# A change to a kernel

A Trainium2 kernel in raw Bass. Each change is traced through the code before it is run; then its result is given, and at the end why.

## The inputs

From the reference program:

~~~python
D_MODEL = 1024
BATCH = 1
SEQ = 256
DEPTH = 2
N_MIXERS = 4
N_HEADS = 8
HEAD_DIM = D_MODEL // N_HEADS
ROPE_THETA = 10000.0
Q_BLOCK = 128
HG_CHUNK = 64
DA_HALF = HEAD_DIM // 2
NSA_GROUPS = 2
NSA_HPG = N_HEADS // NSA_GROUPS
CMP_BLOCK = 32
CMP_STRIDE = 16
SLC_BLOCK = 64
SLC_TOPK = 16
WINDOW = 512
NSA_Q_BLOCK = 64
D_FF = 2816
N_EXPERTS = 8
TOP_K = 2
D_FF_EXPERT = 3584
MOE_BLOCK = 128
LN_EPS = 1e-5
NEG = -1e30
FORCE = 1e9
DEEPNORM_ALPHA = (2 * DEPTH) ** 0.25
DEEPNORM_BETA = (8 * DEPTH) ** -0.25
N_A_LAYERS = DEPTH // 2
N_B_LAYERS = DEPTH - N_A_LAYERS
CONV_WIDTH = 31
N_HEADS_2 = 16
HEAD_DIM_2 = D_MODEL // N_HEADS_2
D_FF_2 = 4 * D_MODEL
D_PLE = 256
EPS = 1e-6
NEG_BIG = -1e30
_drawn_inputs = setup_inputs
def setup_inputs(seed=0):
    out = dict(first_inputs(seed))
    for name, value in second_inputs(seed + 1).items():
        if name != "x":
            out[name + "_2"] = value
    return out
def setup_inputs(seed=0):
    import zlib
    import numpy as np
    out = dict(_drawn_inputs(seed))
    spreads = {}
    factors = {'hg_lb': 8.0,
     'hg_norm_g': 8.0,
     'da_norm_g': 8.0,
     'mix_norm_2': 3.388,
     'conv_b_pw1_2': 8.0,
     'conv_b_dw_2': 4.07,
     'conv_ln_g_2': 3.149,
     'conv_ln_b_2': 8.0,
     'conv_b_pw2_2': 2.697,
     'kv_norm_2': 6.17,
     'ple_norm_2': 8.0}
    for name, (base, spread) in spreads.items():
        noise = np.random.default_rng([zlib.crc32(name.encode()), seed]).standard_normal(out[name].shape)
        drawn = base * np.exp(spread * noise) if base else spread * noise
        out[name] = __import__('jax').numpy.asarray(drawn.astype(out[name].dtype))
    for name, factor in factors.items():
        out[name] = (out[name] * factor).astype(out[name].dtype)
    return out
~~~

## The kernel

This version passes the check below. Parts that the changes do not touch are left out, as marked.

~~~python
import math
from contextlib import ExitStack
import numpy as np
import concourse.bass as bass
from concourse import mybir
P = 128
D = 1024
SEQ = 256
NB = SEQ // P
KT = D // P
NH = 8
DEPTH = 2
# ... lines 13 to 15 left out
NE = 8
NH2, HD2 = 16, 64
D_PLE = 256
CONV = 31
# ... lines 20 to 22 left out
NEG = -1e30
# ... lines 24 to 27 left out
MAX_EXTRA = SEQ * 2 // (P + 1)
# ... lines 29 to 33 left out
AX = mybir.AxisListType
C_ID, C_AID, C_CAUS = 0, P, 2 * P
C_COS = C_CAUS + 2 * P
C_SIN = C_COS + NB * 32
C_IOTA = C_SIN + NB * 32
C_KEY = C_IOTA + P
C_EVAL = C_KEY + NE
C_ONES = C_EVAL + NE
C_END = C_ONES + P
# ... lines 43 to 47 left out
H_MASK, H_LEV, H_TRI, H_END = 0, NL * P, 16 * P, 17 * P
# ... lines 49 to 51 left out
def constant_table():
# ... lines 53 to 70 left out
    hg = np.concatenate(mask + lev, 1).astype(np.float32)
    c[:, C_CAUS + P:C_CAUS + 2 * P] = np.where(t <= u, 0.0, NEG)
    inv = (10000.0 ** (-np.arange(32, dtype=np.float32) / 32)).astype(np.float32)
    ang = (np.arange(SEQ, dtype=np.float32)[:, None] * inv[None, :]).astype(np.float32)
# ... lines 75 to 81 stand in the diff
    return c, hg
def head_rows():
    return np.zeros((1, 1), np.float32)
class Plan:
# ... lines 86 to 102 left out
    def use(self, chunk, part, told=None):
# ... lines 104 to 142 left out
def _program(nc, t, ctx):
    def sb(name, shape, dt=F32):
        return ctx.enter_context(nc.sbuf_tensor(name, shape, dt))
    def sem(name):
        return ctx.enter_context(nc.semaphore(name))
    acc = ctx.enter_context(nc.psum_tensor("acc", [P, 4, W], F32))
    up = ctx.enter_context(nc.psum_tensor("up", [P, 2, W], F32))
    tp = ctx.enter_context(nc.psum_tensor("tp", [P, 2, W], F32))
    raw = sb("raw", [P, RAW, CH // 2])
    ring = raw[:, 0:2 * RING, :].rearrange("p (c a) n -> p c (a n)", a=2)
    cst = sb("cst", [P, C_END])
    h = sb("h", [P, NB, D])
    xT = sb("xT", [P, 2, KT, SEQ], F32R)
    xTh, xTl = xT[:, 0], xT[:, 1]
# ... lines 157 to 161 left out
    wh = sb("wh", [P, SPLITS, CH // 2], F32R)
    wl = sb("wl", [P, SPLITS, CH // 2], F32R)
    hTh = sb("hTh", [P, 2, W], F32R)
    hTl = sb("hTl", [P, 2, W], F32R)
    arena = sb("arena", [P, 5, 2 * D])
    pe_parts = sb("pe_parts", [P, 2, W], F32R)
    vecs = sb("vecs", [P, 10, KT])
    cols, rowcols = vecs[:, 0:7, :], vecs[:, 7:10, :]
# ... lines 170 to 176 stand in the diff
    sc = sb("sc", [P, NB, 8])
    ss = sb("ss", [P, NB, NH])
    rs = sb("rs", [P, NB, NH])
    lam = sb("lam", [P, 4 * 64 + 8])
    gn = sb("gn", [P, P])
    att = sb("att", [P, 4, 8])
    LN_BIAS, RMS_BIAS = att[:, 0, 6:7], att[:, 0, 7:8]
    few_rows = sb("few_rows", [P, 16 * NB * NE])
    rt = few_rows[:, :].rearrange("p (i b n) -> p i b n", i=16, b=NB)
    ex = lam[:, 0:8 * NE].rearrange("p (i n) -> p i n", i=8)
    slot = sb("slot", [P, NB, NE + MAX_EXTRA])
    gate = sb("gate", [P, NB, NE + MAX_EXTRA])
# ... lines 189 to 193 left out
    few = ncT
    bf = sb("bf", [P, NH2])
    ident = cst[:, C_ID:C_ID + P]
    aident = cst[:, C_AID:C_AID + P]
    ones = cst[:, C_ONES:C_ONES + P]
    tri = big[:, H_TRI:H_TRI + P]
    iota = cst[:, C_IOTA:C_IOTA + P]
# ... lines 201 to 229 left out
    xgh, xgl = xTh[:, :, 0:P], xTl[:, :, 0:P]
# ... lines 231 to 235 left out
    token_no = lam[:, 262:262 + NB]
    yeh, yel = xTh[:, :, P:2 * P], xTl[:, :, P:2 * P]
    pick = arena[:, 2, 0:2 * P].rearrange("p (b n) -> p b n", b=NB)
    give = arena[:, 2, 2 * P:4 * P].rearrange("p (b n) -> p b n", b=NB)
    pickT = hTl[:, 1, 0:2 * P]
# ... lines 241 to 295 left out
    T_moe = pl.take_turns(4)
# ... lines 297 to 305 left out
        def at(per, plus):
            n = first * per + plus
            return n if isinstance(reg, int) else reg * per + n
# ... lines 309 to 321 left out
    after = []
# ... lines 323 to 366 left out
    s_turned_in = sem("s_turned_in")
    s_vecs = sem("s_vecs")
# ... lines 369 to 372 left out
    s_pe, s_pw, s_pT, s_pTe, s_pp, s_ppe, s_pk, s_pr = (
        sem(n) for n in ("ple_in", "ple_weights", "ple_turned", "ple_copied", "ple_product", "ple_out", "ple_kept", "ple_rows"))
    s_qz = sem("s_qz")
    s_ncz = sem("s_ncz")
# ... lines 377 to 385 left out
    d_ch = sem("d_ch")
# ... lines 387 to 389 left out
        sem(n) for n in ("hg_decay", "hg_exp", "hg_scaled", "hg_scores", "hg_masked", "hg_out", "hg_square", "hg_gated"))
    at_S, at_sm, at_e, at_w, at_T, at_Te, at_O, at_sq, at_og = (
        sem(n) for n in ("at_scores", "at_masked", "at_exp", "at_weights", "at_turned", "at_copied", "at_out",
                         "at_square", "at_kept"))
    s_hn = sem("s_hn")
    s_hid_hi, s_hid = sem("hidden_high"), sem("hidden_low")
# ... lines 396 to 402 stand in the diff
    cv_diag, cv_tap, cv_sum = sem("conv_diagonals"), sem("conv_taps"), sem("conv_sums")
    f_L, f_T, f_A, f_D, f_C, f_CT, f_ct = (
        sem(n) for n in ("f_logits", "f_turned", "f_act", "f_vec", "f_sum", "f_sumT", "f_sumT_sb"))
    s_wh, s_wl = sem("s_wh"), sem("s_wl")
    hg_lev = sem("hg_lev")
    hg_x = sem("hg_x")
# ... lines 409 to 414 stand in the diff
    s_y = sem("s_y")
    s_kept = sem("rows_kept")
    s_over = sem("s_over")
# ... lines 418 to 421 left out
    def hidden(u, tile, tokens=slice(0, SEQ)):
        if u == 7:
            return [a[:, tile, tokens] for a in (xTh, xTl)]
        at = tile % 2 * SEQ
# ... lines 426 to 444 left out
    def _(sp):
# ... lines 446 to 501 left out
        def load_half(at, t_, p, w, k, cols_, n, waits=True):
# ... lines 503 to 541 left out
        for i, d in enumerate(after):
# ... lines 543 to 549 left out
            for u in range(8):
                cols_chunk(d["c_f"] + 2 * u, t["ffn_w1_2"][i], u * W)
                rows_chunk(d["c_f"] + 2 * u + 1, t["ffn_w2_2"][i], u * W, 4)
                if u == 3:
                    if i == 0:
                        sp.wait_ge(cv_dw, 1)
                        sp.wait_ge(cv_tap, CONV * len(CV_PE))
# ... lines 557 to 569 left out
    def _(pool):
# ... lines 571 to 581 left out
        with nc.allow_non_contiguous_dma(reason="small parameters"):
# ... lines 583 to 594 left out
            nc.gpsimd.memset(ncT[:, :], 0.0).then_inc(s_ncz, 1)
            pool.wait_ge(s_ncz, 1)
            pool.wait_ge(hg_og, NH * NB)
            clear_halves(0)
            for i, s in enumerate(((t["ln_g"][0, 1], t["ln_b"][0, 1]), (t["ln_g"][1, 0], t["ln_b"][1, 0]),
# ... lines 600 to 604 left out
                if i == 1:
                    pool.wait_ge(at_og, NH * NB)
                    for x, a in enumerate((t["mix_norm_2"][0], t["mix_norm_2"][1], t["kv_norm_2"], t["ffn_norm_2"][0],
                                           t["ffn_norm_2"][1], t["ple_norm_2"][0], t["ple_norm_2"][1], t["conv_b_dw_2"][0],
                                           t["conv_ln_g_2"][0], t["conv_ln_b_2"][0])):
                        pool.dma_start(vec_rows[x * KT:(x + 1) * KT, :], a.rearrange("(k p) -> k p", p=P)).then_inc(s_rowform, 16)
                    pool.dma_start(wdw_rows, t["conv_w_dw_2"][0]).then_inc(s_rowform, 16)
            chain = 0
            def link(ins):
                nonlocal chain
                chain += 1
                ins.then_inc(p_ch, 1)
                pool.wait_ge(p_ch, chain)
# ... lines 618 to 620 left out
                link(nc.gpsimd.tensor_tensor(out, a[..., 0:1], a[..., 1:2], ALU.add))
            for b in range(NB):
                pool.wait_ge(s_norm, N_LN2 + b + 1)
                pool.dma_start(kept[b * P:(b + 1) * P, :], h[:, b, :]).then_inc(s_kept, 16)
# ... lines 625 to 631 stand in the diff
            for e in range(1, NE):
                link(nc.gpsimd.tensor_tensor(rank[:, e:e + 1], rank[:, e - 1:e], over[:, e:e + 1], ALU.add))
            link(nc.gpsimd.tensor_copy(extra[:, 1 + MAX_EXTRA:2 + MAX_EXTRA], rank[:, NE - 1:NE]))
            link(nc.gpsimd.tensor_copy(extra[:, 0:1], cst[:, C_EVAL + LAST:C_EVAL + NE]))
            for j in range(MAX_EXTRA):
                oh, wk = ex[:, 2, :], rt[:, 12]
                ohw = oh.unsqueeze(1).broadcast_to([P, NB, NE])
                link(nc.gpsimd.tensor_scalar(oh, rank, float(j + 1), None, ALU.is_equal))
                link(nc.gpsimd.tensor_tensor(oh, oh, over, ALU.mult))
                link(nc.gpsimd.tensor_tensor(ex[:, 3, :], oh, cst[:, C_EVAL:C_EVAL + NE], ALU.mult))
# ... lines 642 to 648 stand in the diff
            pool.sem_inc(s_rd, 1)
            def fetch(at):
                pool.wait_ge(moe["row_f"], at(1, 0))
# ... lines 652 to 662 left out
            pool.wait_ge(s_ppe, 8)
# ... lines 664 to 671 left out
    def _(act):
        f = nc.scalar.activation
        chain = 0
        def link(ins):
            nonlocal chain
            chain += 1
            ins.then_inc(a_ch, 1)
            act.wait_ge(a_ch, chain)
        def copy_turn(t_, out, in_):
            act.wait_ge(s_T, t_ + 1)
            f(out, in_, ACT.Copy).then_inc(s_Te, 1)
        warmed = 0
        def warm_up(func, **kw):
            nonlocal warmed
            f(warm[warmed % NB], ident[:, 0:1], func, **kw)
            warmed += 1
        nsplit, last_split = 0, before_moe
        def split(n=1):
            nonlocal nsplit
            for _ in range(n):
# ... lines 692 to 695 left out
                if q == 0:
                    act.wait_ge(s_first, 16)
                    f(wh[:, 0, 0:D], raw_half(0)[:, 0:D], ACT.Copy).then_inc(s_qh, 1)
                    act.wait_ge(s_second, 16)
                    f(wh[:, 0, D:2 * D], raw_half(0)[:, D:2 * D], ACT.Copy).then_inc(s_hi, 1)
# ... lines 701 to 707 left out
                f(wh[:, q % SPLITS, :], raw_half(q), ACT.Copy).then_inc(s_hi, 1)
                nsplit += 1
        def turn_hi(tt, out, in_, **kw):
            act.wait_ge(s_T, tt + 1)
            f(out, in_, ACT.Copy, **kw).then_inc(s_Th, 1)
        def to_channels(t0, gain=None, order=BLOCKS, places=range(2 * NB), hi=xTh):
            for x in places:
# ... lines 715 to 717 left out
                src = bank_of(tt).rearrange("p (k n) -> p k n", k=4)
# ... lines 719 to 728 left out
        def step_copy_halves(tt, chunk, b, scale=1.0):
            act.wait_ge(s_T, tt + 1)
            src = tp[:, tt % 2, :].rearrange("p (k n) -> p k n", k=4)
# ... lines 732 to 744 left out
        def layer_norms(turned=None, between=None, gain=None, bias=LN_BIAS):
# ... lines 746 to 760 left out
        def ple_out(n):
            act.wait_ge(s_pp, n + 1)
            f(p_out[:, n % 4 * W:(n % 4 + 1) * W], (acc[:, 0, :], acc[:, 1, :], up[:, 1, :], acc[:, 0, :])[n] if n < 4 else acc[:, n - 4, :],
              ACT.Copy).then_inc(s_ppe, 1)
# ... lines 765 to 782 left out
        for i, c in enumerate(HG_CHUNKS):
# ... lines 784 to 801 left out
            if i == 6:
                act.wait_ge(s_lbA, 1 + NB)
                f(lf_first[0], lf[:, :, 0:HALF], ACT.Copy).then_inc(hg_fh, 1)
# ... lines 805 to 814 left out
            if i == 3:
                act.wait_ge(s_big, 16)
                for b in range(NB):
                    f(lev[b][:, :, :], big[:, H_LEV + (1 - b) * P:H_LEV + (1 - b) * P + 2 * W].rearrange("p (a n) -> p a n", a=2),
                      ACT.Copy).then_inc(hg_lev, 1)
        act.wait_ge(s_lbA, 1 + 2 * NB)
        act.wait_ge(s_up, g_hg + 8 * NB)
        for n in range(NH * NB + 3):
            if n == 1:
                f(lfh[:, :, HALF:W], lf[:, :, HALF:W], ACT.Copy).then_inc(hg_fh, 1)
            elif 2 <= n < 2 + NB:
                f(lfh[:, n - 2, W:D], lf[:, n - 2, W:D], ACT.Copy).then_inc(hg_fh, 1)
# ... lines 827 to 830 left out
            if 3 <= n < NH * NB + 3:
# ... lines 832 to 834 left out
                if b == 0:
                    f(hgX, hg_cross, ACT.Copy).then_inc(hg_x, 1)
# ... lines 837 to 843 left out
        def mlp(g0, ts, gate, width, down_halves, scale=None, after_turns=None, by_block=False):
# ... lines 845 to 865 left out
        for w, w_hi in ((wr, wrh), (wf, wfh)):
            f(w_hi[:, :, :], w[:, :, :], ACT.Copy).then_inc(s_wh, 1)
        mlp(g_ff, t_ff, ACT.Silu, HALF, 1, by_block=True)
# ... lines 869 to 872 left out
        for c in range(6):
# ... lines 874 to 880 left out
            if c == 1:
                act.wait_ge(s_cst, 16)
                for part, src in ((ident_r, ident), (mask_r, causal[:, P:2 * P])):
                    f(part, src, ACT.Copy).then_inc(at_mask, 1)
# ... lines 885 to 894 left out
        for n in range(NA + 3):
            if n < NA:
                exps(n, n % NB, 0, pair_bank(n), 4)
            if 1 <= n <= NA:
# ... lines 899 to 901 left out
                f(half[:, m % 2, 0:w], tp[:, m % 2, 0:w], ACT.Copy).then_inc(at_Te, 1)
# ... lines 903 to 907 left out
        warm_up(ACT.Sqrt)
# ... lines 909 to 911 left out
        for i in range(DEPTH):
            f(half[:, i, :], up[:, i, :], ACT.Copy).then_inc(s_pTe, 1)
        split(1)
        to_channels(T_dao)
        split(2)
# ... lines 917 to 935 stand in the diff
            if x >= SPLITS:
                freed_by, n = (("up", t_), ("used", 3 * t_ - 1), ("down", t_ - 1), ("used", 3 * t_), ("gate", t_ + 1),
                               ("used", 3 * t_ + 1))[p]
                if x < 2 * SPLITS + 1 and isinstance(at(1, 0), int):
                    freed_by, n = {3: ("used", 1), 4: ("gate", 1), 5: ("used", 2), 6: ("up", 1)}[x]
                act.wait_ge(moe[freed_by], at({"used": 3 * EU}.get(freed_by, EU), n) if x >= FIRST else n)
            f(wh[:, x % SPLITS, :], raw[:, x % RAW, :], ACT.Copy).then_inc(moe["hi"], 1)
        def gathered(at, q):
            act.wait_ge(moe["gath"], at(2, q + 1))
            f(xgh[:, 4 * q:4 * q + 4, :], acc[:, 2 + q, :].rearrange("p (k n) -> p k n", k=4), ACT.Copy).then_inc(moe["xgh"], 1)
        def turned_hidden(at, t_):
            act.wait_ge(moe["T"], at(EU, t_))
            f(hTh[:, 0, :], tp[:, 0, :], ACT.Copy).then_inc(moe["Th"], 1)
        def gate_act(at, t_):
            act.wait_ge(moe["gate"], at(EU, t_ + 1))
            wait_count(act, moe["st"], at(EU, t_))
            f(half[:, 0, :], up[:, 0, :], ACT.Silu).then_inc(moe["act"], 1)
        def expert_out(at):
            act.wait_ge(moe["down"], at(EU, EU))
            f(yeh, acc[:, 0:2, :].rearrange("p a (k n) -> p (a k) n", n=P), ACT.Copy, scale=gs[:, 0:1]).then_inc(moe["yeh"], 1)
        def expert(at, before, following):
            for t_ in range(1, EU + 1):
# ... lines 958 to 970 left out
                if t_ == 3 and before is None:
                    f(y, h[:, :, :], ACT.Copy, scale=ALPHA).then_inc(s_y, 1)
                if t_ == 5:
                    act.wait_ge(moe["turned"], at(1, 1))
                    f(pickT, tp[:, 1, 0:2 * P], ACT.Copy)
                    f(gs[:, :], tp[:, 1, 2 * P:2 * P + 1], ACT.Copy).then_inc(moe["pickT"], 1)
                if down:
                    split_half(at, t_, 5)
                for q in range(2):
                    if t_ == EU - 1 and following is not None:
                        if q == 0:
                            act.wait_ge(moe["up"], at(EU, EU))
                        gathered(following, q)
# ... lines 984 to 991 stand in the diff
        split_half(start, 0, 3)
        gate_act(start, 0)
        for p in range(2):
            split_half(start, 1, p)
# ... lines 996 to 1012 left out
        act.wait_ge(s_vecs, 2)
# ... lines 1014 to 1023 left out
        def conv_sum(i):
            k = CV_PE[i]
            act.wait_ge(cv_tap, CONV * (i + 1))
            f(cT[:, k, :], acc[:, i, 0:SEQ], ACT.Identity, bias=rowcols[:, 0, k:k + 1]).then_inc(cv_sum, 1)
        def diagonals(xs):
            for x in xs:
# ... lines 1030 to 1033 left out
                f(diag[:, x % DIAGS, :], ident, ACT.Copy, scale=wdw[:, CV_PE[x // CONV], x % CONV:x % CONV + 1]).then_inc(cv_diag, 1)
        for c in range(4):
# ... lines 1036 to 1041 left out
            for b in range(NB):
# ... lines 1043 to 1045 left out
                f(half[:, b, HALF:W], half[:, b, HALF:W], ACT.Sigmoid).then_inc(s_act, 1)
# ... lines 1047 to 1057 left out
        for x, (b, q) in enumerate(COLUMNS):
# ... lines 1059 to 1067 left out
                f(xTh[:, 4 * q:4 * q + 4, b * P:(b + 1) * P], stage[:, tt % 2, :].rearrange("p (k n) -> p k n", k=4),
                  ACT.Copy).then_inc(s_Th, 1)
        split(2)
        for i, d in enumerate(after):
            if i == 1:
                to_channels(d["T_q"], 2, COLUMNS, range(2, 4))
                mean_squares(H_Q)
                row_roots(H_Q)
                split(1)
# ... lines 1077 to 1082 stand in the diff
                        for b in range(NB):
                            tt = d["t_kv"][NB * (c - 1) + b]
                            act.wait_ge(s_T, tt + 1)
                            for z in kz:
                                ins = f(z[:, 4 * (c - 1):4 * c, b * P:(b + 1) * P],
                                        tp[:, tt % 2, :].rearrange("p (k n) -> p k n", k=4), ACT.Copy)
# ... lines 1089 to 1099 left out
                f(ncT[0:NH2, :], acc[0:NH2, 1, 0:SEQ], ACT.Copy, scale=-1.0).then_inc(f_ct, 1)
# ... lines 1101 to 1114 left out
                for n in range(NA + 2):
                    if n < NA:
                        exps(n, n % NB, NA, at_s[:, n % 2], 2)
                    if 1 <= n <= NA:
# ... lines 1119 to 1121 left out
                        f(half[:, m % 2, 0:w], tp[:, m % 2, 0:w], ACT.Copy).then_inc(at_Te, 1)
# ... lines 1123 to 1136 left out
            def squared(u, x):
# ... lines 1138 to 1141 left out
                f(hidden_pair(u, x)[0], stage[:, x, :], ACT.Copy).then_inc(s_hid_hi, 1)
# ... lines 1143 to 1172 left out
            for c in range(2):
# ... lines 1174 to 1178 left out
                for b in range(NB):
                    if c == 0 and b == 1:
                        split()
                    if i == 1 and c == 1 and b == 1:
                        for n in range(2):
                            act.wait_ge(s_up, d["g_p"] + 4 + n)
                            cols_ = slice(n * HALF, (n + 1) * HALF)
                            f(half[:, b, cols_], (up[:, b, 0:HALF], acc[:, 0, 0:HALF])[n], ACT.Sigmoid, scale=row_scale[b]).then_inc(s_act, 1)
# ... lines 1187 to 1208 left out
    def _(dve):
        V = nc.vector
        chain = 0
        def link(ins):
            nonlocal chain
            chain += 1
            ins.then_inc(d_ch, 1)
            dve.wait_ge(d_ch, chain)
# ... lines 1217 to 1258 left out
        def layer_norm(src, a0=None, turned=None, between=None, gain=None, halves=False):
# ... lines 1260 to 1305 left out
        turned = 0
# ... lines 1307 to 1337 left out
        def scaled(n):
# ... lines 1339 to 1348 left out
            over = lambda x, levels: x[:, j, at].unsqueeze(1).broadcast_to([P, levels, P])
# ... lines 1350 to 1353 left out
        for i, c in enumerate(HG_CHUNKS):
            if i < 7:
                split()
            for b in range(NB):
# ... lines 1358 to 1362 left out
                st = stage[:, g % 2, :]
# ... lines 1364 to 1377 left out
                else:
                    V.tensor_tensor(o[:, b, (c - 6) * W:(c - 5) * W].rearrange("p (j n) -> p j n", n=P),
                                    hf.rearrange("p (j n) -> p j n", n=P),
                                    gn[:, :].unsqueeze(1).broadcast_to([P, 4, P]), ALU.mult).then_inc(s_st, 1)
                last_turn[g % 2] = t_hg[s] if t_hg[s] is not None else last_turn[g % 2]
            e3 = lb_cols
            if i == 2:
# ... lines 1385 to 1389 left out
                V.tensor_tensor(lb_diag, ident.unsqueeze(1).broadcast_to([P, KT, P]),
                                e3[:, 3, :].unsqueeze(2).broadcast_to([P, KT, P]), ALU.mult).then_inc(lb_D, 1)
            if i < 7:
                split()
            if i == 0:
# ... lines 1395 to 1399 left out
                V.tensor_tensor(e3[:, 0:3, :], e3[:, 0:3, :], e3[:, 3:4, :].broadcast_to([P, 3, KT]), ALU.subtract).then_inc(s_lbD, 1)
            elif i == 3:
                dve.wait_ge(lb_P, 1)
                link(V.tensor_scalar(omlb, lb, -1.0, 1.0, ALU.mult, ALU.add))
                dve.sem_inc(s_lbD, 1)
            elif i == 6:
                dve.wait_ge(hg_fh, 1)
                V.tensor_tensor(lf_first[1], lf[:, :, 0:HALF], lf_first[0].bitcast(F32), ALU.subtract).then_inc(hg_fl, 1)
        for n in range(NH * NB + 3):
            if 1 <= n < 2 + NB:
                dve.wait_ge(hg_fh, n + 1)
                at = (slice(0, NB), slice(HALF, W)) if n == 1 else (n - 2, slice(W, D))
                V.tensor_tensor(lfl[:, at[0], at[1]], lf[:, at[0], at[1]], lfh[:, at[0], at[1]].bitcast(F32),
                                ALU.subtract).then_inc(hg_fl, 1)
# ... lines 1414 to 1433 left out
        def head_norms(k):
            dve.wait_ge(s_hn, k + 1)
            link(V.reciprocal(rs[:, :, :], rs[:, :, :]))
            for b in range(NB):
                ob = o[:, b, :].rearrange("p (j n) -> p j n", n=P)
                V.tensor_tensor(ob, ob, rs[:, b, :].unsqueeze(2).broadcast_to([P, NH, P]), ALU.mult).then_inc(s_norm, 1)
# ... lines 1440 to 1443 left out
        layer_norm(accb, A_HG, turned=T_ff, between=split)
# ... lines 1445 to 1479 left out
        dve.sem_inc(s_lbD, 1)
# ... lines 1481 to 1483 left out
        for w, w_hi, w_lo in ((wr, wrh, wrl), (wf, wfh, wfl)):
            V.tensor_tensor(w_lo[:, :, :], w[:, :, :], w_hi[:, :, :].bitcast(F32), ALU.subtract).then_inc(s_wl, 1)
        mlp(g_ff, t_ff, HALF, HALF, 1, by_block=True)
        layer_norm(accb, A_FF, turned=T_da)
        tmp = flat(half[:, :, :]).rearrange("p (i u n) -> p i u n", i=4, u=8)
        def da_maximum(n):
            w = P * (n % NB + 1)
            dve.wait_ge(at_S, n + 1)
            V.tensor_reduce(att[:, n % 4, 0:2], pair_bank(n)[:, :, 0:w], AX.X, ALU.max, negate=True).then_inc(at_sm, 1)
        dve.wait_ge(s_cst, 16)
        for s in range(12):
            g, c, b = g_da + s, s // NB, s % NB
            if s == 1:
                split(1)
            if b == 0 and s > 0:
                split()
# ... lines 1500 to 1505 stand in the diff
                link(V.tensor_scalar(nlam, lam[:, 258:259], -LAM_INIT, None, ALU.add))
            if s == 11:
                da_maximum(0)
            dve.wait_ge(s_up, g + 1)
            src = up[:, g % 2, :]
            if c < 4:
                if s >= 2:
                    dve.wait_ge(s_T, t_da[s - 2] + 1)
                x = src.rearrange("p (u m n) -> p u m n", m=2, n=32)
# ... lines 1515 to 1520 left out
                dve.sem_inc(da_rotated, 1)
                V.tensor_tensor(dst[:, :, 0, :], tmp[:, 0], tmp[:, 1], ALU.subtract)
                link(V.tensor_tensor(dst[:, :, 1, :], tmp[:, 2], tmp[:, 3], ALU.add))
                dve.sem_inc(s_st, 1)
            else:
                V.tensor_copy(v[:, b, (c - 4) * W:(c - 3) * W], src).then_inc(s_st, 1)
# ... lines 1527 to 1540 left out
        def maxima(n, w, masked):
            behind(masked)
            V.tensor_reduce(att[:, n % 2, 0:2], at_s[:, n % 2, :, 0:w], AX.X, ALU.max, negate=True).then_inc(at_sm, 1)
# ... lines 1544 to 1565 left out
        to_channels(T_dao)
        split(3)
        layer_norm(accb, A_DA, turned=T_moe)
        dve.wait_ge(s_rl, 2)
# ... lines 1570 to 1588 stand in the diff
        link(V.tensor_tensor(G, one1, wide(d21), ALU.mult))
        link(V.tensor_scalar(d21, d21, -1.0, 1.0, ALU.mult, ALU.add))
# ... lines 1591 to 1601 stand in the diff
            V.tensor_tensor(wl[:, x % SPLITS, :], raw[:, x % RAW, :], wh[:, x % SPLITS, :].bitcast(F32),
# ... lines 1603 to 1612 stand in the diff
                            xgh[:, 4 * q:4 * q + 4, :].bitcast(F32), ALU.subtract).then_inc(moe["xg"], 1)
        def turned_hidden(at, t_):
            dve.wait_ge(moe["Th"], at(EU, t_))
            V.tensor_tensor(hTl[:, 0, :], tp[:, 0, :], hTh[:, 0, :].bitcast(F32), ALU.subtract).then_inc(moe["Te"], 1)
        def gate_times_up(at, t_):
            dve.wait_ge(moe["act"], at(EU, t_ + 1))
            dve.wait_ge(moe["up"], at(EU, t_ + 1))
            V.tensor_tensor(stage[:, 0, :], half[:, 0, :], up[:, 1, :], ALU.mult).then_inc(moe["st"], 1)
        def expert_out(at):
            dve.wait_ge(moe["yeh"], at(1, 1))
            V.scalar_tensor_tensor(yel, acc[:, 0:2, :].rearrange("p a (k n) -> p (a k) n", n=P), gs[:, 0:1], yeh.bitcast(F32),
                                   ALU.mult, ALU.subtract).then_inc(moe["yel"], 1)
        def add(at, n, bank):
# ... lines 1626 to 1628 left out
            V.tensor_tensor(yb, yb, bank, ALU.add).then_inc(moe["added"], 1)
        def expert(at, before, following, column, by_dma=False):
            for t_ in range(1, EU + 1):
                adds = before is not None and t_ in (3, 4)
                if t_ < EU or following is not None:
                    for p in (2, 3):
# ... lines 1635 to 1640 left out
                        if p == 2 and t_ == 5 and following is not None:
                            dve.wait_ge(moe["turned"], at(1, 1))
# ... lines 1643 to 1653 left out
                if t_ == EU - 1 and following is not None:
                    for q in range(2):
                        gathered(following, q)
                        split_half(at, t_ + 1, q)
                    gate_times_up(at, t_)
                elif t_ < EU or following is not None:
                    gate_times_up(at, t_)
                    if t_ < EU - 1 or following is not None:
                        for q in range(2):
                            split_half(at, t_ + 1, q)
# ... lines 1664 to 1669 stand in the diff
            split_half(start, 0, p)
        split_half(start, 1, 0)
        gate_times_up(start, 0)
        split_half(start, 1, 1)
# ... lines 1674 to 1689 left out
        dve.wait_ge(s_vecs, 2)
# ... lines 1691 to 1695 left out
        layer_norm(y, turned=T_cv, between=add_second, gain=0, halves=True)
        row_scales(H_CV)
        def tap(j, tiles):
            for k in tiles:
                src = uT[:, k, j:j + SEQ]
# ... lines 1701 to 1707 left out
        r2 = rows[:, :].rearrange("p (m n) -> p m n", m=2)
        for s in range(8):
# ... lines 1710 to 1716 left out
            dve.sem_inc(cv_n, 1)
# ... lines 1718 to 1733 left out
        dve.sem_inc(s_rows_free, 1)
# ... lines 1735 to 1739 left out
        dve.sem_inc(cv_dw, 1)
# ... lines 1741 to 1746 left out
        for b in range(NB):
# ... lines 1748 to 1750 left out
            dve.sem_inc(s_Te, 2)
            dve.sem_inc(s_norm, 1)
# ... lines 1753 to 1763 left out
        for i, d in enumerate(after):
# ... lines 1765 to 1854 left out
            def squared(u, x):
                wait_act()
                if u > 0:
                    both = half[:, x, :].rearrange("p (a n) -> p a n", a=2)
# ... lines 1859 to 1956 left out
    def _(pe):
        mm = nc.tensor.matmul
# ... lines 1959 to 1966 left out
        def turn_place(t0, src, x, order=BLOCKS):
# ... lines 1968 to 1973 left out
        def keep_busy(bank, n):
            for _ in range(n):
                mm(bank[:, 0:P], ident, ident, start=True, stop=True)
# ... lines 1977 to 1989 left out
        def few_columns(n, w_hi, w_lo, done, bank=up[:, 0, :]):
            for k in range(KT):
                for i, (w, x) in enumerate(((w_hi, xTh), (w_lo, xTh), (w_hi, xTl))):
                    ins = mm(bank[0:n, 0:SEQ], w[:, k, :], x[:, k, :], start=(k == 0 and i == 0),
                             stop=(k == KT - 1 and i == 2))
            ins.then_inc(done, 1)
# ... lines 1996 to 2017 left out
        def turn_step(g, tt, nk, bank=None):
            pe.wait_ge(s_st, g + 1)
            if bank is None:
                turn_bank(tt)
                bank = tp[:, tt % 2, :]
# ... lines 2023 to 2025 left out
        def xT_ready(b, t0):
            pe.wait_ge(s_Te, t0 + 2 * b + 2)
# ... lines 2028 to 2308 left out
        def ple_product(i, b, c, bank):
            for k in range(2):
                ins = mm(bank, p_T[i][:, k, b * P:(b + 1) * P], p_w[i][:, k, c * W:(c + 1) * W], start=(k == 0), stop=(k == 1))
            ins.then_inc(s_pp, 1)
# ... lines 2313 to 2342 stand in the diff
            pe.wait_ge(moe["picked"], at(1, 1))
            for q in range(2):
                for k in range(4 * q, 4 * q + 4):
                    for b in range(NB):
                        ins = mm(acc[:, 2 + q, (k % 4) * P:(k % 4 + 1) * P], h[:, b, k * P:(k + 1) * P], pick[:, b, :],
                                 start=(b == 0), stop=(b == NB - 1))
                ins.then_inc(moe["gath"], 1)
        def number_rows(at):
            pe.wait_ge(moe["picked"], at(1, 1))
            for b in range(NB):
                ins = mm(acc[:, 2, 0:1], pick[:, b, :], token_no[:, b:b + 1], start=(b == 0), stop=(b == NB - 1))
            ins.then_inc(moe["row"], 1)
        def turn_fetched(at):
            pe.wait_ge(moe["fetched"], at(16, 0))
            pe.wait_ge(moe["row_f"], at(1, 0))
            for q in range(2):
                for k in range(4):
                    ins = nc.tensor.transpose(acc[:, 2 + q, k * P:(k + 1) * P], fetched[:, (4 * q + k) * P:(4 * q + k + 1) * P], ident)
                ins.then_inc(moe["gath"], 1)
# ... lines 2362 to 2371 left out
        def gate_products(at, t_, experts=None):
            wait_count(pe, moe["act"], at(EU, t_))
            for part in range(2):
                if experts is not None:
                    pe.wait_ge(moe["xg"], experts(2, part + 1))
                gate_up(at, t_, 0, part).then_inc(moe["gate" if part else "used"], 1)
# ... lines 2378 to 2380 left out
        def turn_hidden(at, t_):
            pe.wait_ge(moe["st"], at(EU, t_))
            wait_count(pe, moe["Te"], at(EU, t_ - 1))
            for k in range(4):
                ins = nc.tensor.transpose(tp[:, 0, k * P:(k + 1) * P], stage[:, 0, k * P:(k + 1) * P], ident)
            ins.then_inc(moe["T"], 1)
        def down_products(at, t_, p, before):
            pe.wait_ge(moe["Te"], at(EU, t_))
# ... lines 2389 to 2399 left out
        def give_back(at, b, banks):
            pe.wait_ge(moe["pickT"], at(1, 1))
            for n, bank in enumerate(banks):
# ... lines 2403 to 2408 stand in the diff
                ins = mm(tp[:, 1, 2 * P:2 * P + 1], give[:, b, :], ones[:, 0:1], start=(b == 0), stop=(b == NB - 1))
            ins.then_inc(moe["turned"], 1)
        def expert(at, before, following, by_dma=False):
            for t_ in range(1, EU + 1):
# ... lines 2413 to 2428 left out
                if t_ == 4:
                    turn_choice(at)
                if t_ == 5 and following is not None and not by_dma:
# ... lines 2432 to 2438 stand in the diff
        up_products(start, 0)
        expert(start, None, counter(0, 1), by_dma=True)
        with pe.Fori(0, LAST - 1) as i:
            expert(counter(i, 1), counter(i, 0), counter(i, 2), by_dma=True)
# ... lines 2443 to 2460 left out
        def enter_cv(b, part):
            if part == 0:
# ... lines 2463 to 2471 left out
                else:
                    pe.wait_ge(s_ppe, 8)
                    keep_busy(acc[:, 3, :], 5)
        def taps(i):
            k = CV_PE[i]
            for j in range(CONV):
                x = CONV * i + j
                pe.wait_ge(cv_diag, x + 1)
                mm(acc[:, i, 0:SEQ], diag[:, x % DIAGS, :], uT[:, k, j:j + SEQ], start=(j == 0),
                   stop=(j == CONV - 1)).then_inc(cv_tap, 1)
# ... lines 2482 to 2504 left out
        for i, d in enumerate(after):
            if i == 1:
                def turn_rest(part):
                    if part == 0:
                        turn_ready(d["T_q"], H_Q, range(2, 4), COLUMNS)
                def gate_logits(part):
# ... lines 2511 to 2517 stand in the diff
                def first_queries(part):
                    if part == 1:
                        for x in BLOCK[0]:
                            turn_place(d["T_q2"], h, x)
                def gate_sums(part):
                    if part == 0:
# ... lines 2524 to 2527 left out
                        mm(acc[:, 0, NH2:2 * NH2], tri, lg[:, 1, :], start=False, stop=True).then_inc(f_C, 1)
# ... lines 2529 to 2643 left out
USED = ["x", "hg_w_in", "hg_lb", "hg_norm_g", "hg_w_out", "da_w_in", "da_lam", "da_norm_g", "da_w_out",
# ... lines 2645 to 2649 left out
def declare(nc, inputs):
    arrays, t = {}, {}
    consts, hg_tables = constant_table()
    given = {n: inputs[n] for n in USED} | {"consts": consts, "hg_tables": hg_tables, "headrow": head_rows()}
# ... lines 2654 to 2666 left out
~~~

## The check

Each version is built for the chip and then run in the instruction-level simulator with its race detector on. The run must end, and the outputs must be finite and agree with the reference within bounds. A version can fail by a data race, a semaphore race, a deadlock, NaN or inf, wrong values, a read of memory that it has not written, or a refusal by the build. The simulator fills memory that was never written with NaN and refuses most reads of bytes that still belong to an earlier tile.

## Change 1, to the kernel above

~~~diff
--- before.py
+++ after.py
@@ -75,7 +75,7 @@
     for b in range(NB):
         c[:, C_COS + 32 * b:C_COS + 32 * b + 32] = np.cos(ang[b * P:b * P + P])
         c[:, C_SIN + 32 * b:C_SIN + 32 * b + 32] = np.sin(ang[b * P:b * P + P])
-    c[:, C_IOTA:C_IOTA + P] = t
+    c[:, C_IOTA:C_IOTA + P] = t + 1
     c[:, C_KEY:C_KEY + NE] = NE - np.arange(NE)
     c[:, C_EVAL:C_EVAL + NE] = np.arange(NE)
     c[:, C_ONES:C_ONES + P] = 1.0
@@ -170,7 +170,8 @@
     wdw = sb("wdw", [P, KT, CONV])
     wr = sb("wr", [P, KT, NE])
     wf = sb("wf", [P, KT, NH2])
-    wrh, wrl = (sb(n, [P, KT, NE], F32R) for n in ("wrh", "wrl"))
+    wr_parts = sb("wr_parts", [P, KT, 2 * NE], F32R)
+    wrh, wrl = wr_parts[:, :, 0:NE], wr_parts[:, :, NE:2 * NE]
     wfh, wfl = (sb(n, [P, KT, NH2], F32R) for n in ("wfh", "wfl"))
     bnd = sb("bnd", [P, 2, 6])
     mv = sb("mv", [P, NB, 2])
@@ -396,7 +397,7 @@
     s_last = sem("last_squares")
     s_h, s_sq, s_ms, s_rt, s_r = (sem(n) for n in ("rows_ready", "squared", "mean_square", "root", "row_scale"))
     s_rl, s_rp, s_ra, s_rd = sem("router_logits"), sem("router_places"), sem("router_act"), sem("router_done")
-    moe = {n: sem(f"moe_{n}") for n in ("picked", "gath", "xgh", "xg", "turned", "pickT", "gate", "up", "act", "st", "T", "Th", "Te",
+    moe = {n: sem(f"moe_{n}") for n in ("picked", "given", "gath", "xgh", "xg", "turned", "pickT", "gate", "up", "act", "st", "T", "Th", "Te",
                                       "hi", "lo", "used", "down", "yeh", "yel", "give", "added", "row", "row_f", "row_no", "fetched")}
     m_ready = [sem(f"moe_ready{r}") for r in range(RAW)]
     cv_dw, cv_n = sem("conv_done"), sem("conv_normed")
@@ -409,6 +410,7 @@
     lb_T, lb_D, lb_P = (sem(n) for n in ("bound_turned", "bound_diagonals", "bound_rows"))
     hg_fh, hg_fl = sem("hg_fh"), sem("hg_fl")
     s_few = sem("s_few")
+    s_gap = sem("router_gap")
     s_kb = sem("key_bias")
     at_mask = sem("mask_parts")
     da_rotated = sem("da_bank_read")
@@ -625,7 +627,7 @@
             pool.wait_ge(s_ppe, 4)
             pool.dma_start(p_kept[0], p_out).then_inc(s_pk, 16)
             over, rank = ex[:, 0, :], ex[:, 1, :]
-            w2 = rt[:, 4]
+            w2 = slot[:, :, 0:NE]
             pool.wait_ge(s_cst, 16)
             pool.wait_ge(s_over, 1)
             link(nc.gpsimd.tensor_copy(rank, over))
@@ -642,7 +644,7 @@
                 total(extra[:, 1 + j:2 + j], ex[:, 3, :])
                 link(nc.gpsimd.tensor_tensor(wk, w2, ohw, ALU.mult))
                 total(slot[:, :, NE + j:NE + j + 1], wk)
-                link(nc.gpsimd.tensor_scalar(slot[:, :, NE + j], slot[:, :, NE + j], -1.0 - P, None, ALU.add))
+                link(nc.gpsimd.tensor_scalar(slot[:, :, NE + j], slot[:, :, NE + j], -1.0 * P, None, ALU.add))
                 link(nc.gpsimd.tensor_tensor(wk, gate[:, :, 0:NE], ohw, ALU.mult))
                 total(gate[:, :, NE + j:NE + j + 1], wk)
             link(nc.gpsimd.tensor_copy(extra_i[:, 0:2 + MAX_EXTRA], extra[:, :]))
@@ -917,19 +919,11 @@
         norm_root(0)
         to_channels(T_moe, places=BLOCK[0])
         norm_root(1)
-        for n in range(3):
+        for n in range(2):
             ple_out(n)
         to_channels(T_moe, places=BLOCK[1])
-        ple_out(3)
-        act.wait_ge(s_ncz, 1)
-        act.wait_ge(s_rl, 1)
-        f(few[0:NE, :], up[0:NE, 0, 0:SEQ], ACT.Copy).then_inc(s_few, 1)
-        act.wait_ge(s_turned_in, 1)
-        f(vecs[:, :, :], tp[:, 0, 0:10 * KT].rearrange("p (a k) -> p a k", k=KT), ACT.Copy).then_inc(s_vecs, 1)
-        f(wdw[:, :, :], tp[:, 1, 0:KT * CONV].rearrange("p (k j) -> p k j", j=CONV), ACT.Copy).then_inc(s_vecs, 1)
-        act.wait_ge(s_ra, 1)
-        f(rt[:, 7, :, 0:1], rt[:, 7, :, 0:1], ACT.Sigmoid).then_inc(s_rp, 1)
-        warm_up(ACT.Silu)
+        ple_out(2)
+        warm_up(ACT.Sigmoid)
         def split_half(at, t_, p):
             x = half_no(t_, p)
             act.wait_ge(m_ready[x % RAW], at(PASS // RAW * 16, 16 * (x // RAW + 1)))
@@ -984,8 +978,15 @@
                     if t_ < EU - 1 or following is not None:
                         split_half(at, t_ + 1, q)
         start = counter(0, 0)
-        for p in range(2):
-            split_half(start, 0, p)
+        split_half(start, 0, 0)
+        act.wait_ge(s_turned_in, 1)
+        f(vecs[:, :, :], tp[:, 0, 0:10 * KT].rearrange("p (a k) -> p a k", k=KT), ACT.Copy).then_inc(s_vecs, 1)
+        f(wdw[:, :, :], tp[:, 1, 0:KT * CONV].rearrange("p (k j) -> p k j", j=CONV), ACT.Copy).then_inc(s_vecs, 1)
+        act.wait_ge(s_gap, 1)
+        f(rt[:, 7, :, 0:1], rt[:, 7, :, 0:1], ACT.Sigmoid).then_inc(s_rp, 1)
+        ple_out(3)
+        warm_up(ACT.Silu)
+        split_half(start, 0, 1)
         for q in range(2):
             gathered(start, q)
         split_half(start, 0, 2)
@@ -1077,6 +1078,7 @@
                 for c in range(4):
                     split()
                     if c == 1:
+                        act.wait_ge(s_ncz, 1)
                         act.wait_ge(f_L, 1)
                         f(few[0:NH2, :], acc[0:NH2, 3, 0:SEQ], ACT.Copy).then_inc(s_few, 1)
                     if 1 <= c <= 2:
@@ -1500,6 +1502,7 @@
             if s == 9:
                 link(V.tensor_tensor(few_rows[:, 0:P], ident, iota, ALU.mult))
                 link(V.tensor_reduce(token_no[:, 0:1], few_rows[:, 0:P], AX.X, ALU.add))
+                link(V.tensor_scalar(token_no[:, 0:1], token_no[:, 0:1], -1.0, None, ALU.add))
                 link(V.tensor_scalar(token_no[:, 1:2], token_no[:, 0:1], float(P), None, ALU.add))
                 dve.wait_ge(s_lbA, 1 + 2 * NB + 1)
                 link(V.tensor_tensor(lam[:, 258:259], lam[:, 257:258], lam[:, 256:257], ALU.subtract))
@@ -1570,19 +1573,20 @@
         L, one1, one2, w1, w2, tot, G = (rt[:, i] for i in range(7))
         d21 = rt[:, 7, :, 0:1]
         m1, m2, r1, r2 = (rt[:, 8 + i, :, 0:1] for i in range(4))
-        key = cst[:, C_KEY:C_KEY + NE].unsqueeze(1).broadcast_to([P, NB, NE])
+        key = cst[:, C_KEY:C_KEY + NE]
         wide = lambda a: a.broadcast_to([P, NB, NE])
-        link(V.tensor_copy(L, up[:, 0, 0:NB * NE].rearrange("p (b n) -> p b n", b=NB)))
-        for mx, r, oh, wk, src in ((m1, r1, one1, w1, L), (m2, r2, one2, w2, w1)):
+        link(V.tensor_reduce(L, up[:, 0, 0:2 * NB * NE].rearrange("p (b s n) -> p b n s", b=NB, s=2), AX.X, ALU.add))
+        for mx, r, oh, src in ((m1, r1, one1, L), (m2, r2, one2, w1)):
             link(V.tensor_reduce(mx, src, AX.X, ALU.max))
-            link(V.tensor_tensor(oh, src, wide(mx), ALU.is_equal))
-            link(V.tensor_tensor(oh, oh, key, ALU.mult))
+            if oh is one2:
+                V.tensor_tensor(d21, m1, m2, ALU.subtract).then_inc(s_gap, 1)
+            for b in range(NB):
+                ins = V.scalar_tensor_tensor(oh[:, b, :], src[:, b, :], mx[:, b, :], key, ALU.is_equal, ALU.mult)
+            link(ins)
             link(V.tensor_reduce(r, oh, AX.X, ALU.max))
             link(V.tensor_tensor(oh, oh, wide(r), ALU.is_equal))
             if oh is one1:
-                link(V.tensor_scalar(wk, oh, NEG, None, ALU.mult))
-                link(V.tensor_tensor(wk, wk, src, ALU.add))
-        link(V.tensor_tensor(d21, m1, m2, ALU.subtract))
+                link(V.scalar_tensor_tensor(w1, one1, NEG, L, ALU.mult, ALU.add))
         link(V.tensor_tensor(tot, one1, one2, ALU.add))
         dve.sem_inc(s_ra, 1)
         dve.wait_ge(s_rp, 1)
@@ -1591,11 +1595,7 @@
         link(V.tensor_tensor(w1, one2, wide(d21), ALU.mult))
         link(V.tensor_tensor(gate[:, :, 0:NE], G, w1, ALU.add))
         dve.wait_ge(s_rl, 3)
-        link(V.tensor_tensor(w2, tot, up[:, 1, 0:NB * NE].rearrange("p (b n) -> p b n", b=NB), ALU.mult))
-        link(V.tensor_scalar(slot[:, :, 0:NE], w2, -1.0, None, ALU.add))
-        over, rank = ex[:, 0, :], ex[:, 1, :]
-        link(V.tensor_scalar(over, up[:, 1, NB * NE:(NB + 1) * NE], float(P), None, ALU.is_gt))
-        dve.sem_inc(s_over, 1)
+        link(V.tensor_tensor(slot[:, :, 0:NE], tot, up[:, 1, 0:NB * NE].rearrange("p (b n) -> p b n", b=NB), ALU.mult))
         def split_half(at, t_, p):
             x = half_no(t_, p)
             dve.wait_ge(moe["hi"], at(PASS, x + 1))
@@ -1603,10 +1603,11 @@
                             ALU.subtract).then_inc(moe["lo"], 1)
         def choose(column):
             for b in range(NB):
-                V.tensor_scalar(pick[:, b, :], iota, slot[:, b, column], None, ALU.is_equal)
+                ins = V.tensor_scalar(pick[:, b, :], iota, slot[:, b, column], None, ALU.is_equal)
+            ins.then_inc(moe["picked"], 1)
             for b in range(NB):
                 ins = V.tensor_scalar(give[:, b, :], iota, slot[:, b, column], gate[:, b, column], ALU.is_equal, ALU.mult)
-            ins.then_inc(moe["picked"], 1)
+            ins.then_inc(moe["given"], 1)
         def gathered(at, q):
             dve.wait_ge(moe["xgh"], at(2, q + 1))
             V.tensor_tensor(xgl[:, 4 * q:4 * q + 4, :], acc[:, 2 + q, :].rearrange("p (k n) -> p k n", k=4),
@@ -1664,6 +1665,9 @@
         start = counter(0, 0)
         choose(slice(0, 1))
         split_half(start, 0, 0)
+        dve.wait_ge(s_rl, 4)
+        link(V.tensor_scalar(ex[:, 0, :], up[:, 1, NB * NE:(NB + 1) * NE], float(P), None, ALU.is_gt))
+        dve.sem_inc(s_over, 1)
         for q in range(2):
             gathered(start, q)
         for p in range(1, 4):
@@ -2313,30 +2317,32 @@
         turn_block(T_moe, h, 0, normed(N_LN2))
         pe.wait_ge(s_pw, 16 * DEPTH)
         pe.wait_ge(s_pTe, DEPTH)
-        for n, bank in enumerate((acc[:, 0, :], acc[:, 1, :], up[:, 1, :])):
-            ple_product(0, n // 2, n % 2, bank)
+        def logits(b):
+            xT_ready(b, T_moe)
+            for k in range(KT):
+                mm(up[:, 0, 2 * NE * b:2 * NE * (b + 1)], xTh[:, k, b * P:(b + 1) * P], wr_parts[:, k, :], start=k == 0, stop=False)
+                ins = mm(up[:, 0, 2 * NE * b:2 * NE * b + NE], xTl[:, k, b * P:(b + 1) * P], wrh[:, k, :], start=False, stop=k == KT - 1)
+            ins.then_inc(s_rl, 1)
+        pe.wait_ge(s_wl, 2)
+        ple_product(0, 0, 0, acc[:, 0, :])
+        ple_product(0, 0, 1, acc[:, 1, :])
+        logits(0)
         turn_block(T_moe, h, 1, normed(N_LN2))
-        pe.wait_ge(s_ppe, 1)
-        ple_product(0, 1, 1, acc[:, 0, :])
-        pe.wait_ge(s_wl, 2)
-        xT_ready(NB - 1, T_moe)
-        few_columns(NE, wrh, wrl, s_rl)
-        pe.wait_ge(s_few, 1)
-        for b in range(NB):
-            ins = nc.tensor.transpose(up[:, 0, b * NE:(b + 1) * NE], few[0:NE, b * P:(b + 1) * P], ident[0:NE, 0:NE])
-        ins.then_inc(s_rl, 1)
+        ple_product(0, 1, 0, up[:, 1, :])
+        logits(1)
         pe.wait_ge(s_Te, T_moe + 4)
         pe.wait_ge(s_rowform, 11 * 16)
         nc.tensor.transpose(tp[:, 0, 0:10 * KT], vec_rows, ident[0:10 * KT, 0:10 * KT])
         for k in range(KT):
             ins = nc.tensor.transpose(tp[:, 1, k * CONV:(k + 1) * CONV], wdw_rows[:, k * P:(k + 1) * P], ident[0:CONV, 0:CONV])
         ins.then_inc(s_turned_in, 1)
-        keep_busy(up[:, 1, :], 10)
+        ple_product(0, 1, 1, acc[:, 0, :])
+        pe.wait_ge(s_ppe, 3)
         pe.wait_ge(s_ra, 1)
         tot = rt[:, 5]
-        mm(up[:, 1, 0:NE], tri, tot[:, 0, :], start=True, stop=True)
-        mm(up[:, 1, NE:2 * NE], ones, tot[:, 0, :], start=True, stop=False)
-        mm(up[:, 1, NE:2 * NE], tri, tot[:, 1, :], start=False, stop=True)
+        both = tot.rearrange("p b n -> p (b n)")
+        mm(up[:, 1, 0:2 * NE], tri, both, start=True, stop=False)
+        mm(up[:, 1, NE:2 * NE], ones, tot[:, 0, :], start=False, stop=True).then_inc(s_rl, 1)
         mm(up[:, 1, 2 * NE:3 * NE], ones, tot[:, 0, :], start=True, stop=False)
         mm(up[:, 1, 2 * NE:3 * NE], ones, tot[:, 1, :], start=False, stop=True).then_inc(s_rl, 1)
         def gather(at):
@@ -2403,6 +2409,7 @@
                 mm(bank, pickT[:, b * P:(b + 1) * P], yeh[:, 4 * n:4 * n + 4, :], start=True, stop=False)
                 mm(bank, pickT[:, b * P:(b + 1) * P], yel[:, 4 * n:4 * n + 4, :], start=False, stop=True).then_inc(moe["give"], 1)
         def turn_choice(at):
+            pe.wait_ge(moe["given"], at(1, 1))
             for b in range(NB):
                 nc.tensor.transpose(tp[:, 1, b * P:(b + 1) * P], pick[:, b, :], ident)
             for b in range(NB):
@@ -2432,7 +2439,6 @@
                     pe.wait_ge(moe["added"], before(4, 8))
                     gather(following)
         start = counter(0, 0)
-        keep_busy(acc[:, 3, :], 8)
         pe.wait_ge(s_vecs, 2)
         gather(start)
         gate_products(start, 0, start)
@@ -2511,7 +2517,7 @@
                     if part == 0:
                         few_columns(NH2, wfh, wfl, f_L, acc[:, 3, :])
                     else:
-                        pe.wait_ge(s_few, 2)
+                        pe.wait_ge(s_few, 1)
                         for b in range(NB):
                             ins = nc.tensor.transpose(acc[:, 2, b * NH2:(b + 1) * NH2], few[0:NH2, b * P:(b + 1) * P], ident[0:NH2, 0:NH2])
                         ins.then_inc(f_T, 1)
~~~

### Trace

1. The diff, in order.
 - Constant table: `C_IOTA` becomes `t + 1`.
 - `wrh`, `wrl` become column slices of `wr_parts` [P, KT, 16].
 - Semaphores `moe["given"]` and `s_gap` are new.
 - Pool: `w2` is `slot[:, :, 0:NE]`; the extra-column offset is `-1.0 * P`.
 - ACT: the `few` copy for the router goes; the `vecs`/`wdw` copies, the sigmoid and `ple_out(3)` move behind `split_half(start, 0, 0)`; the `s_ncz` wait moves to the later `few` copy.
 - DVE: `token_no` gets a `-1.0`; the logits come from a `tensor_reduce` of `up[:, 0, 0:32]`; the top-2 loop is fused; `slot` is written directly; `over` moves behind a wait for `s_rl` 4; `choose` increments `picked` and `given`.
 - PE: `logits(b)` replaces `few_columns`; products are reordered; the counting matmuls in `up[:, 1]` increment `s_rl` twice; two `keep_busy` calls go; `turn_choice` waits on `given`; `s_few` is awaited at 1.

2. Does the iota shift keep the numbers? `slot` used to be count − 1, matched against 0..127. It is now `tot` times the inclusive count, so 1..128 for a chosen token and 0 otherwise; 0 matches no entry of `t + 1`. Extras: count 129 gave 129 − 129 = 0 and now gives 129 − 128 = 1, again the first place. `token_no` sums `ident * iota`, giving t + 1, and the added `-1.0` restores t before column 1 adds P. Other users of `iota`, if any, are in lines left out.

3. Are the logits right? For b = 0 the columns are 0:16 and for b = 1 they are 16:32. `xTh` times `wr_parts` fills the wrh and wrl halves; `xTl` times `wrh` adds onto columns 0:8 of the block. The reduction over `s` adds both halves, giving the three products of `few_columns`. The b = 1 `start` clears written-bits over the whole bank, as the Trainium skill's PSUM page states, but b = 0 is finished by then and its data stay. DVE's wait for `s_rl` 2 follows both blocks. ACT's `up[:, i, :]` copies, former readers of the bank, are closed by `pe.wait_ge(s_pTe, DEPTH)`.
 `wr_parts` is written under both slice names before `s_wl` reaches 2, which PE awaits.

4. Is the removed `pe.wait_ge(s_ppe, 1)` missed? Product 3 overwrites `acc[:, 0]`, which `ple_out(0)` reads. PE first waits for `s_Te` at `T_moe + 4`, which needs the block-1 turns; ACT performs those after `ple_out(0)` and `ple_out(1)`, and ACT is strict FIFO. It closes. `up[:, 1]` from product 2 is guarded by `s_ppe` 3 before the counting matmuls.

5. Can the new order hang? ACT: `ple_out(2)` needs `s_pp` 3, issued after `turn_block` 1, whose norms precede. Then `split_half(0, 0)`, then `s_turned_in`, then `s_gap`. DVE gives `s_gap` inside the top-2 loop after `s_rl` 2. PE needs `s_ppe` 3 and `s_ra`, neither behind ACT's later waits. DVE's `split_half(start, 0, 0)` needs `hi` 1, which ACT has already issued. `s_rl` 4 needs only `s_ra`. `ple_out(3)` needs `s_pp` 4, issued before PE's `s_ppe` wait. No cycle.

6. Top-2 loop. `oh[:, b]` compares with the [P, 1] scalar `mx[:, b]` and multiplies by `key`; only the b = 1 instruction is linked, but DVE is FIFO, so its increment follows b = 0. `d21` is written after the linked `m2`; ACT's in-place sigmoid waits for `s_gap`, and DVE reads it again after `s_rp`. `w1 = one1 * NEG + L` matches the old pair. Closed.

7. `given`: one increment per `choose`, one `at(1, 1)` wait per `turn_choice`; `turned` follows the matmuls that read `give`, and the printed following `choose` site waits on it. `s_few` is now incremented once before PE's wait of 1, and `s_ncz` precedes that copy.

8. The counting matmuls. `mm(up[:, 1, 0:2 * NE], tri, both, start=True, stop=False)` writes columns 0:16; `ones` with `tot[:, 0]` adds onto 8:16, where the bits are set, and now carries `.then_inc(s_rl, 1)`: value 3. Directly behind, with no wait, come two matmuls into `up[:, 1, 2 * NE:3 * NE]`, columns 16:24, the second bringing `s_rl` to 4. The values are right, including 8:16 = tri·tot1 + ones·tot0.

9. Who reads that bank in between? DVE runs `dve.wait_ge(s_rl, 3)` and then reads `up[:, 1, 0:NB * NE]` into `slot`. All eight 2 KiB banks are separate; columns 0:16 and 16:24 both lie in `up[:, 1]`, on all 128 partitions, so in every quadrant. Is the third or fourth matmul ordered against this read? Before: the one `s_rl` increment for the counts came after the last matmul, so value 3 covered all of them. Now value 3 covers only the first two. PE waits for nothing from DVE until `gather`'s `picked`, which is after both matmuls; DVE waits for `s_rl` 4 only after `choose` and a split. So nothing orders the write of 16:24 and the read of 0:16. The Trainium skill's PSUM page says a TensorE write and a VectorE read in one bank and quadrant collide even at disjoint columns, and asks for guarding by bank.

10. Could DVE always be late? Between `s_ra` and the read stand `s_rp` and a few small linked operations. The sigmoid depends on `s_gap`, given before several further DVE steps, so `s_rp` may already be met. The delay is timing, not an order, and DVE can wake on value 3 just as the third matmul starts.

11. The `over` read after `s_rl` 4 takes `up[:, 1, 16:24]` after `picked`. PE's next writer of that bank is `up_products`, behind `gate_products`, whose `xg` wait is fed by DVE's later `gathered`. That one is ordered.

12. Weighing: arithmetic, waits and operand forms close. The one open pair is step 9, a same-bank PE write and DVE read without an order; it depends on the detector judging by bank. The printed code otherwise signals a bank once all its writes are issued, as with `turned` and `s_turned_in`. The forecast is a data race reported as a PSUM bank conflict in `up[:, 1]`.

Verdict before the run: it fails with a data race (chance of passing: 35 in 100).

### Result

The version failed with a data race.

~~~text
PsumBankConflict: PSUM bank conflict (core 0): DVE READ(up) and the earlier PE WRITE(up) both use PSUM bank 5, partitions 0-31, and nothing orders them: the earlier instruction is PE instruction #2297 and engine DVE is only synchronized with PE instructions through #2295.
Prior Instruction I-10436 :  PE Matmult out=[dt.float32@up_set+528:[[1024, 128], [1, 8]]] in=[dt.float32@few_rows_set+88:[[256, 128], [1, 8]], dt.float32@cst_set+784:[[912, 128], [1, 128]]] start_tensor_calc=False stop_tensor_calc=True tile_size=(128, 128) tile_position=(0, 0)  update:S[router_logits]++1
Current Instruction I-5374 : DVE TensorTensor wait:S[router_logits]>=3 out=[dt.float32@slot_set:[[22, 128], [11, 2], [1, 8]]] in=[dt.float32@few_rows_set+80:[[256, 128], [1, 16]], dt.float32@up_set+512:[[1024, 128], [1, 16]]] op=AluOpType.mult  update:S[d_ch]++1
~~~

## Trying a fix

Step 9 found it: I-10436, #2297, is the fourth counting matmul, writing `up`+528 in bank 5; DVE's I-5374 reads `up`+512 after `s_rl` 3, which covers only #2295. Moving the totals to `up[:, 0]` separates the banks and keeps the early count.

~~~diff
--- before.py
+++ after.py
@@ -1667,5 +1667,5 @@
         split_half(start, 0, 0)
         dve.wait_ge(s_rl, 4)
-        link(V.tensor_scalar(ex[:, 0, :], up[:, 1, NB * NE:(NB + 1) * NE], float(P), None, ALU.is_gt))
+        link(V.tensor_scalar(ex[:, 0, :], up[:, 0, 0:NE], float(P), None, ALU.is_gt))
         dve.sem_inc(s_over, 1)
         for q in range(2):
@@ -2344,6 +2344,6 @@
         mm(up[:, 1, 0:2 * NE], tri, both, start=True, stop=False)
         mm(up[:, 1, NE:2 * NE], ones, tot[:, 0, :], start=False, stop=True).then_inc(s_rl, 1)
-        mm(up[:, 1, 2 * NE:3 * NE], ones, tot[:, 0, :], start=True, stop=False)
-        mm(up[:, 1, 2 * NE:3 * NE], ones, tot[:, 1, :], start=False, stop=True).then_inc(s_rl, 1)
+        mm(up[:, 0, 0:NE], ones, tot[:, 0, :], start=True, stop=False)
+        mm(up[:, 0, 0:NE], ones, tot[:, 1, :], start=False, stop=True).then_inc(s_rl, 1)
         def gather(at):
             pe.wait_ge(moe["picked"], at(1, 1))
~~~

DVE's logits reduction from `up[:, 0]` is linked before `s_ra`, so the totals may overwrite that bank. The `over` read waits for `s_rl` 4, and `gate_products` reuses the bank only after `xg`, which the later `gathered` feeds. Counts stay unchanged. The remaining risk is a later fault of the change that the first stop hid, perhaps in left-out lines. Chance of passing: 80 in 100.

The patched version passed the check.

The run confirms the cure on the simulator; the patched version was not run on a chip. The totals and DVE's read of columns 0:16 no longer share a bank, no wait is added, and the early `s_rl` increment stays. `s_ra` orders the new write after the logits reduction. That `gate_products` reuses `up[:, 0]` rests on the left-out `gate_up`, though `gate_act` does read its result there.

## Why change 1 failed

The deciding rule is in the message and on the Trainium skill's PSUM page: a TensorE write and a VectorE read in one bank and quadrant collide even at disjoint columns. Before the change the third increment of `s_rl` sat on the last counting matmul, and that protected the same read. By that page an overlap on a chip raises an error and can corrupt the read, so a chip is exposed too (not run).

The trace in hindsight. The forecast was right. Step 9 decided it, with steps 8 and 10. Step 5 is false at "`s_rl` 4 needs only `s_ra`": PE also passes `pe.wait_ge(s_ppe, 3)`, `pe.wait_ge(s_rowform, 11 * 16)` and others first; no cycle follows. Step 12 is false at "otherwise signals a bank once all its writes are issued": `logits(0)` raises `s_rl` to 1 while `logits(1)` has still to write columns 16:32 of `up[:, 0]`; there the reader waits for 2. Step 4 is false at "ACT performs those": PE makes the turns in `turn_block`, and ACT's `to_channels`, which stands after `ple_out(0)` and `ple_out(1)`, copies them. Step 7's "printed following `choose` site" rests on left-out lines: only the `turned` wait is printed. Step 11's writer of the bank and step 4's source of `s_Te` do so too. Step 2 is false at "1..128 for a chosen token": a chosen token beyond the first 128 of its expert gets 129 or more, as its own sentence on extras shows; such a value matches no entry of `t + 1` either. The result settles step 12's doubt: the detector reports the pair by bank and partitions, though the columns are disjoint. The patched version passed, so no other fault of the change showed behind this one.

To carry over. When a change adds an earlier semaphore increment within a series of matmuls into one PSUM bank, check that no read or write of another engine released by it can meet the later matmuls in the same bank and 32-partition quadrant, even at other columns.
